# A change to a kernel

A Trainium2 kernel in raw Bass. Each change is traced through the code before it is run; then its result is given, and at the end why.

## The inputs

From the reference program:

~~~python
D_MODEL = 1024
BATCH = 1
SEQ = 256
DEPTH = 2
HEAD_DIM = 64
ATTN_SCALE = HEAD_DIM ** -0.5
SWA_HEADS = D_MODEL // 128
SWA_KV_HEADS = SWA_HEADS // 4
SWA_GROUP = SWA_HEADS // SWA_KV_HEADS
SWA_WINDOW = 128
SWA_BLOCK = 128
SC_WIDTH = D_MODEL // 2
SC_KSIZE = 3
MOBA_HEADS = D_MODEL // 128
MOBA_BLOCK = 256
MOBA_TOPK = 3
MOBA_QCHUNK = 32
N_ALIBI_HEADS = SWA_HEADS + MOBA_HEADS
FFN_HIDDEN = -(-8 * D_MODEL // (3 * 256)) * 256
ALPHA = (2 * DEPTH) ** 0.25
BETA = (8 * DEPTH) ** -0.25
LN_EPS = 1e-5
A_Q = SWA_HEADS * HEAD_DIM
A_KV = SWA_KV_HEADS * HEAD_DIM
C_QKV = MOBA_HEADS * HEAD_DIM
PROJ_SIZES = (A_Q, A_KV, A_KV,
              SC_WIDTH, SC_WIDTH, SC_WIDTH,
              C_QKV, C_QKV, C_QKV,
              D_MODEL, D_MODEL, D_MODEL)
PROJ_SPLITS = tuple(int(s) for s in np.cumsum(PROJ_SIZES)[:-1])
PROJ_WIDTH = int(sum(PROJ_SIZES))
GRID_W = 64
CTX_LEN = 256
N_MIXERS = 2
N_A_LAYERS = (DEPTH + 1) // 2
N_B_LAYERS = DEPTH // 2
CHUNK = 64
def setup_inputs(seed=0):
    out = dict(first_inputs(seed))
    for name, value in second_inputs(seed + 1).items():
        if name != "x":
            out[name + "_2"] = value
    return out
def setup_inputs(seed=0):
    import zlib
    import numpy as np
    out = dict(_drawn_inputs(seed))
    spreads = {}
    factors = {'attn_sinks': 8.0,
     'norm_mix_g_2': 5.526,
     'norm_ffn_g_2': 5.124,
     'final_norm_g_2': 2.714,
     'mlstm_conv_b_2': 8.0,
     'mlstm_igate_b_2': 8.0,
     'mlstm_head_norm_g_2': 8.0,
     'ret_group_norm_g_2': 8.0}
    for name, (base, spread) in spreads.items():
        noise = np.random.default_rng([zlib.crc32(name.encode()), seed]).standard_normal(out[name].shape)
        drawn = base * np.exp(spread * noise) if base else spread * noise
        out[name] = jnp.asarray(drawn.astype(out[name].dtype))
    for name, factor in factors.items():
        out[name] = (out[name] * factor).astype(out[name].dtype)
    return out
~~~

## The kernel

This version passes the check below. Parts that the changes do not touch are left out, as marked.

~~~python
import concourse.bass as bass
from concourse import mybir
from contextlib import ExitStack
F32 = mybir.dt.float32
U32 = mybir.dt.uint32
ALU = mybir.AluOpType
ACT = mybir.ActivationFunctionType
X_AXIS = mybir.AxisListType.X
P = 128
D = 1024
KT = D // P
SEQ = 256
TT = SEQ // P
DEPTH = 2
# ... lines 15 to 26 left out
EXPERTS = 16
# ... lines 28 to 35 left out
class BankPlan:
    REL, EV, TICK, HOLD = "rel", "ev", "tick", "hold"
# ... lines 38 to 41 left out
    def plan(self, stage, entries, times=1):
# ... lines 43 to 76 left out
    def full(self, stage, key, i=0):
        _, v, per, _, _ = self.units[stage, key]
        return i * per + v
    def free(self, stage, key, i=0):
        _, _, _, u, per = self.units[stage, key]
        return i * per + (u + 1)
    def emptied(self, stage, key, i=0):
# ... lines 84 to 89 left out
        ins.then_inc(self.sem, 1)
        self.n += 1
        self.eng.wait_ge(self.sem, self.n)
def view(ap, *dims):
    names = "abcd"[:len(dims)]
    return ap.rearrange(f"p ({' '.join(names)}) -> p {' '.join(names)}", **dict(zip(names[1:], dims[1:])))
def spread(ap, n):
    return ap.unsqueeze(2).to_broadcast([ap.shape[0], ap.shape[1], n])
BLOCK1_ONLY = False
OUT_STORES = 2
PAIRS = FFN_TILES // 2
SEVEN = (1, 6, 5, 2, 3, 7, 4)
FIRST = {"b": 0, "aq": 3, "cq": 4, "ck": 5, "cv": 6, "gb": 7, "ga": 9, "gc": 11, "ff": 13}
SEVENS = FIRST["ff"] + PAIRS
RUNS = (0, 4, 7, 9, 11, 13)
def product_banks(q):
    banks = (("A", (5, 6)), ("B", (3, 7)), ("C", (1, 2)), ("D", (4,)))
    return [banks[i] for i in (2, 0, 1, 3)] if q in RUNS else banks
STREAMS = 2
CTX, LAT = 0, 1
DV = D // HEADS
CONV_TAPS = 5
GROUPS = EXPERTS // 4
SPLIT = D // 4
def fwd_col(jt, it):
    return (0, 512, 896, 1152)[jt] + P * (it - jt)
def bwd_col(jt, it):
    return {(0, 0): 0, (0, 2): 128, (0, 3): 256, (1, 0): 384, (1, 1): 512, (1, 2): 640, (1, 3): 768,
            (2, 2): 896, (3, 2): 1024, (3, 3): 1152}[jt, it]
SEEN = [[(0,), (0, 1), (0, 1, 2), (0, 1, 2, 3)], [(0, 1), (1,), (0, 1, 2, 3), (0, 1, 3)]]
COL = [fwd_col, bwd_col]
BEFORE0 = [("o", 0, 0), ("o", 0, 1)]
BESIDE0 = {0: [("o", 0, 2), ("o", 0, 3)], 1: [("v", 1, 0)], 2: [("v", 1, 1)], 3: [("v", 1, 2)], 4: [("v", 1, 3)],
           5: [("o", 1, 0)], 6: [("o", 1, 1)], 7: [("o", 1, 2)]}
BEHIND0 = [("o", 1, 3)]
BESIDE1 = {0: [("kv", 6)], 1: [("kv", 7)], 2: [("g", 0, 2)], 4: [("g", 0, 3)], 6: [("g", 1, 2)],
           8: [("g", 1, 3)]}
def streams_of(layer):
    return (CTX, LAT) if layer == 0 else (LAT,)
def streams_back(layer, g):
    return (LAT, CTX) if layer == 0 and g == GROUPS - 1 else streams_of(layer)
def out_steps(tiles):
    R, last, steps = BankPlan.REL, tiles[-1], []
# ... lines 133 to 140 stand in the diff
        steps += [(kind, i, name)] + [BankPlan.TICK] * (name == "A")
    return steps + [BankPlan.REL] * (i % 2)
def unit_banks(i):
    banks = (("A", (5, 6)), ("B", (3, 7)), ("C", (1, 2)), ("D", (4,)))
    return [banks[n] for n in (2, 0, 1, 3)] if i == 0 else banks
def plan_second(banks):
    R = BankPlan.REL
    hT = [("hT", s, m) for s in (CTX, LAT) for m in range(4)]
    mix0 = list(hT)
    for i in range(4):
        mix0 += half_panel("qk", i)
    mix0 += [("gr",), ("rb",)]
    mix0 += [("v", 0, t) for t in range(4)] + [R] + BEFORE0 + [("rbb",), ("aT",)]
    for h in range(HEADS + 1):
        if h < HEADS:
            mix0 += [("s", h, 0), ("s", h, 1), ("s", h, 2)]
        for key in BESIDE0.get(h, ()):
            mix0 += [key] + [R] * (key[2] == 3)
        if h:
            mix0 += [("h", h - 1, i) for i in range(4)]
    mix0 += BEHIND0 + [R] + [("yT", k) for k in range(KT)]
    mix0 += out_steps(range(4))
    banks.plan("mix0", mix0)
    for m in (2, 3):
        banks.release[banks.stage_panels["mix0"][0] + m] = (banks.full("mix0", ("h", HEADS - 1, 3)), 0, 0)
    plan_moe(banks, 0)
    mix1 = [("hT", LAT, m) for m in range(4)]
    for n in range(2):
        mix1 += [("q", n, 0), ("q", n, 1), R] + [("hT", CTX, m) for m in range(4) if n == 0]
    for i in range(6):
        mix1 += half_panel("kv", i)
    for h in range(HEADS + 1):
        if h < HEADS:
            mix1 += [("s", h, 0), ("s", h, 1)]
        for key in BESIDE1.get(h, ()):
            mix1 += half_panel("kv", key[1]) if key[0] == "kv" else [key] + [R] * (key[2] == 3)
        if h:
            mix1 += [("o", h - 1)]
    mix1 += [("yT", m) for m in range(4)]
    mix1 += out_steps((2, 3))
    banks.plan("mix1", mix1)
    banks.release[banks.stage_panels["mix1"][0] + 4] = (banks.full("mix1", ("o", HEADS - 1)), 0, 0)
    plan_moe(banks, 1)
def expert_steps():
    steps = []
    for g in range(GROUPS):
        a = 4 * g
        steps += [("g", a)] + [("i", 0)] * (g == 0) + [("u", a)] + [("r", 0)] * (g == 0) + [("c", g - 1)] * (g > 0) + [("y", a), ("g", a + 1), ("u", a + 1)]
        steps += [("g", a + 2), ("y", a + 1), ("u", a + 2), ("g", a + 3), ("y", a + 2), ("u", a + 3)]
        steps += [("x", g + 1)] * (g + 1 < GROUPS) + [("y", a + 3)]
    return steps + [("c", GROUPS - 1)]
def besides(layer, kind, e):
    return (kind, e) == ("u", 1) or (layer, kind, e) == (1, "g", 1)
def plan_moe(banks, layer):
    R, EV = BankPlan.REL, BankPlan.EV
    src = streams_of(layer)
    gather = [("x", s, m) for m in range(2) for s in src]
    moe = [("lg",), ("afT",)] + [("gbc", s, n) for s in src for n in range(2)] + [("idx0",)] + gather
    banks.plan(f"moe{layer}", moe)
    order = []
    for kind, e in expert_steps():
        if kind in "guy" and besides(layer, kind, e):
            order += [BankPlan.TICK, (kind, e)]
        elif kind in "guy":
            order += [EV, (kind, e), R]
# ... lines 206 to 214 left out
def second_block(nc, ctx, banks, I, K, out, S):
# ... lines 216 to 219 left out
    ring, arena, ht, x, c, lnp, const, st = (S[n] for n in ("ring", "arena", "ht", "x", "c", "lnp", "const", "st"))
    ident, swap_mat, iota, tok_col, quad = (S[n] for n in ("ident", "swap_mat", "iota", "tok_col", "quad"))
    later_key, earlier_key, par, par2 = (S[n] for n in ("later_key", "earlier_key", "par", "par2"))
    mods = [S["mods_0"], S["mods_now"]]
    psum, pe_done, panel_in = S["psum"], S["pe_done"], S["panel_in"]
    one_col, rep_mat = const[:, 774:775], const[0:32, 776:904]
    router = view(S["par_both"][:, :], DEPTH, P)
    rtc, rt_bias = sb("rtc", [P, 3, KT, 32]), sb("rt_bias", [P, DEPTH, STREAMS, EXPERTS])
# ... lines 228 to 279 left out
    logit_T = arena[:, s0 + 1024:s0 + 1152]
    sil_e = view(arena[:, s0 + 1024:s0 + 2048], 2, HALF)
    rT = view(arena[:, 4096:8192], KT, 2 * SEQ)
# ... lines 283 to 301 left out
        return [arena[:, a:a + SEQ] for a in at]
    def kv_tile(i, h, s):
        if i < 4:
            return kT[:, 2 * i + h, SEQ * s:SEQ * s + SEQ]
        n = i // 2 - 2
        return view(rv[:, 2 * s + i % 2, HALF * n:HALF * n + HALF], 2, 2, P)[:, :, h, :]
    def as_tile(i, a):
        return a if i < 4 else view(a, 2, P)
    rsq = view(arena[:, 15360:15872], TT, 2, DV)
    logg, logg_t, mean = st[:, 80:96], st[:, 96:112], st[:, 128:144]
    mean_th, var_th = view(mean, TT, HEADS), view(st[:, 112:128], TT, HEADS)
    names = ("gain_loaded", "wg_loaded", "gbias_clear", "gbias_loaded", "router_loaded", "ret_loaded",
             "decay_loaded", "gain_free", "squares_ready", "ms_ready", "rms_ready", "xh_ready", "conv_ready", "silu_ready",
             "wg_ready", "abs_ready", "softplus_ready", "rows_ready", "mdiag_ready", "exp_w_ready", "w_ready",
             "yt_ready", "head_ss_ready", "head_ms_ready", "head_rms_ready", "og_ready", "diag_ready", "streams_ready",
             "shift_ready", "aff_exp_ready", "aff_ready", "block_ready", "back_ready",
             "hid_ready", "raw_ready", "logg_abs_ready", "logg_sp_ready", "logg_ready", "decay_ready",
             "kt_ready", "final_ready", "inv_ready", "half_ready", "tile_squares", "tile_ms", "tile_rms", "tile_inv",
             "tile_xh", "rtc_ready", "hT_sums_ready", "kv_sums_ready", "kv_first_ready", "h0_sums_ready",
             "qk_sums_ready", "qk_first_ready", "first_row_ready", "ctx_xh_ready",
             "lat_weighted", "key_swapped")
    Q = {n: sem(n) for n in names}
    gb_in = sem("gb_in")
    mods_rows = S["mods_rows"]
    rows_saved, rows_in = sem("rows_saved"), [sem(f"rows_in_{b}") for b in range(2)]
    side_in = [sem(f"side_in_{h}") for h in range(2)]
    side_g_in = [sem(f"side_g_in_{h}") for h in range(2)]
    def sync(sp, load_panel):
        n = [banks.stage_panels["mix0"][0]]
        def halves(src):
            v = src.rearrange("(h k p) n -> h p k n", h=2, p=P)
            return [(slice(4 * h, 4 * h + 4), v[h]) for h in range(2)]
        def load(width, parts):
            load_panel(n[0], width, parts)
            n[0] += 1
        def experts(layer):
            w = {k: I[f"moe_w_{m}_2"][layer] for k, m in (("g", "gate"), ("u", "up"), ("y", "down"))}
            matrices = [(kind, e) for kind, e in expert_steps() if kind in w]
            rest = [m for m in matrices if not besides(layer, *m)]
            def beside_gate(ks):
                rows = w["g"][1].rearrange("(p j) n -> p j n", p=P)
                for k in ks:
                    sp.dma_start(side_g[k], rows[:, k, :]).then_inc(side_g_in[k // 4], 16)
# ... lines 345 to 351 stand in the diff
                            sp.dma_start(part, rows[:, 4 * h + r * i:4 * h + r * i + r, :]).then_inc(side_in[h], 8 * r)
                    if layer == 1:
                        beside_gate((7,))
                    continue
                if (layer, kind, e) == (1, "y", 0):
                    sp.wait_ge(pe_done, banks.full("mix1", ("yT", 3)))
                    beside_gate(range(7))
                for h in range(2):
                    first, _, _ = banks.release[n[0] - RING]
                    sp.wait_ge(pe_done, first)
                    slot = n[0] % RING
                    sp.dma_start(view(ring[:, slot, :], PANEL // D, D), rows[:, 4 * h:4 * h + 4, :]
                                 ).then_inc(panel_in[slot], 32)
                    n[0] += 1
        wi = I["mlstm_w_in_2"][0]
        for m in (0, 1, 2, 4, 3, 5):
            load(HALF, halves(wi[:, HALF * m:HALF * m + HALF]))
        for m in range(2):
            load(HALF, halves(I["mlstm_w_out_2"][0][:, HALF * m:HALF * m + HALF]))
        experts(0)
        assert n[0] == banks.stage_panels["mix1"][0]
        for m in range(8):
            load(HALF, halves(I["ret_w_in_2"][0][:, HALF * m:HALF * m + HALF]))
        for m in range(2):
            load(HALF, halves(I["ret_w_out_2"][0][:, HALF * m:HALF * m + HALF]))
        experts(1)
        for t, ready in ((0, Q["first_row_ready"]), (1, Q["final_ready"])):
            sp.wait_ge(ready, 1)
            sp.dma_start(out[0, P * t:P * t + P, :], x[:, t, :]).then_inc(S["out_stored"], 16)
    def gpsimd(pool):
        for l in range(DEPTH):
            pool.dma_start(view(router[:, l, :], KT, EXPERTS),
                           I["moe_router_2"][l].rearrange("(k p) e -> p k e", p=P)).then_inc(Q["router_loaded"], 16)
        pool.wait_ge(Q["gbias_clear"], 1)
        pool.dma_start(wg32, I["mlstm_w_in_2"][0][:, 3072:3104].rearrange("(k p) n -> p k n", p=P)).then_inc(Q["wg_loaded"], 16)
        for m, name in enumerate(("igate", "fgate")):
            for d in range(2):
                r = 64 * m + 32 * d
                pool.dma_start(gate_bias[r:r + 8, :], I[f"mlstm_{name}_b_2"][0, d].rearrange("(h a) -> h a", a=1)
                               ).then_inc(Q["gbias_loaded"], 16)
        pool.dma_start(lnp[:, 0, :], I["mlstm_head_norm_g_2"].to_broadcast([P, D])).then_inc(Q["gain_loaded"], 16)
        pool.wait_ge(Q["rows_ready"], 1)
        pool.dma_start(head_rows, lf_rows[0:64, :]).then_inc(rows_saved, 16)
        pool.wait_ge(rows_saved, 16)
        by_head = head_rows.rearrange("(o d r) t -> o d r t", o=1, d=2)
        for h in range(HEADS):
            if h == 1:
                pool.wait_ge(pe_done, banks.full("mix0", ("aT",)))
# ... lines 400 to 402 left out
        pool.wait_ge(pe_done, banks.full("mix0", ("o", 1, 3)))
# ... lines 404 to 409 left out
        pool.wait_ge(pe_done, banks.full("mix1", ("hT", CTX, 3)))
        pool.dma_start(arena[:, 12288:14848], K["ret"]).then_inc(Q["ret_loaded"], 16)
        pool.dma_start(arena[:, 14848:15360], K["rope"]).then_inc(Q["ret_loaded"], 16)
        pool.wait_ge(pe_done, banks.full("mix1", ("g", 1, 3)))
        pool.dma_start(gb[:, LAT, :], mods_rows[1, 0:1, 0:D].to_broadcast([P, D])).then_inc(gb_in, 16)
        pool.wait_ge(pe_done, banks.full("exp1", ("g", 1)))
        pool.dma_start(c[:, 0, :], I["final_norm_g_2"].rearrange("(a d) -> a d", a=1).to_broadcast([P, D])
                       ).then_inc(Q["gain_loaded"], 16)
    def tensor(pe):
        mm, panel, state, transposes = nc.tensor.matmul, S["panel"], S["state"], S["transposes"]
        open_bank, wait_emptied = S["open_bank"], S["wait_emptied"]
# ... lines 421 to 470 left out
        bank = open_bank(pe, "mix0", ("gr",))
# ... lines 472 to 475 left out
        bank = open_bank(pe, "mix0", ("rb",))
# ... lines 477 to 515 left out
        bank = open_bank(pe, "mix0", ("rbb",))
# ... lines 517 to 519 left out
        bank = open_bank(pe, "mix0", ("aT",))
        for m, rows in enumerate((gate_rows, b_rows)):
            for t in range(4):
                last = nc.tensor.transpose(bank[:, 256 * m + 64 * t:256 * m + 64 * t + 64], rows[0:64, P * t:P * t + P],
                                           ident[0:64, 0:64])
# ... lines 525 to 534 left out
                    bank = open_bank(pe, "mix0", ("s", h, j))
                    mm(bank, k[:, P * j:P * j + P], q, start=True, stop=True).then_inc(pe_done, 1)
                bank = open_bank(pe, "mix0", ("s", h, 2))
                for j in range(2):
                    last = mm(bank[:, SEQ * j:SEQ * j + SEQ], k[:, SEQ + P * j:SEQ + P * j + P], q[:, SEQ:2 * SEQ],
                              start=True, stop=True)
                last.then_inc(pe_done, 1)
            beside("mix0", BESIDE0.get(h, ()))
            if h:
                w = wbuf[(h - 1) % 2]
                pe.wait_ge(Q["w_ready"], h)
                for i in range(4):
                    bank = open_bank(pe, "mix0", ("h", h - 1, i))
                    for d in range(2):
                        for j in SEEN[d][i]:
                            a = COL[d](j, i)
                            last = mm(bank[:, (DV + 1) * d:(DV + 1) * (d + 1)], w[d][:, a:a + P], va[:, j, h - 1, :],
                                      start=j == SEEN[d][i][0], stop=j == SEEN[d][i][-1])
                    last.then_inc(pe_done, 1)
        beside("mix0", BEHIND0)
        def turn_heads(layer, half):
            pe.wait_ge(Q["og_ready"], 2 * layer + half + 1)
            if layer == 0:
                for k in range(4 * half, 4 * half + 4):
                    transposes("mix0", ("yT", k), [og[:, t, P * k:P * k + P] for t in range(4)])
                for k in range(4 * half, 4 * half + 4):
                    wait_emptied(pe, "mix0", ("yT", k))
            else:
                for m in (2 * half, 2 * half + 1):
                    transposes("mix1", ("yT", m), [ry[:, t, P * k:P * k + P] for k in (2 * m, 2 * m + 1) for t in range(TT)])
                for m in (2 * half, 2 * half + 1):
                    wait_emptied(pe, "mix1", ("yT", m))
        def project_out(layer, lhs, tiles):
            stage, first, last_tile = f"mix{layer}", tiles[0], tiles[-1]
            base = 4 * layer
            begun = []
            turn_heads(layer, 0)
            slots = [panel(0, HALF), panel(0, HALF)]
            for n in range(2):
                bank = open_bank(pe, stage, ("wo", n, first))
                for k in range(4):
                    mm(bank, lhs[:, k, 0:P], slots[n][:, k, :], start=k == 0, stop=False)
                begun.append(bank)
# ... lines 578 to 585 stand in the diff
                    for t in some:
                        j = t - first
                        last = mm(bank[32 * j:32 * j + 32, 0:P], rtc[:, layer + t // 2, k, :], rT[:, k, P * t:P * t + P],
                                  start=k == 0, stop=k == KT - 1)
                return last
# ... lines 591 to 598 stand in the diff
                            pe.wait_ge(Q["streams_ready"], base + t - first)
                            raw_T(t - 1, 0)
                            raw_T(t - 1, 1)
# ... lines 602 to 613 stand in the diff
            for i in range(n):
                mm(bank, ident, const[:, 0:HALF], start=True, stop=True)
        def moe(layer):
# ... lines 617 to 626 stand in the diff
            gate_rows_bcast(stage, src, 4 * layer)
            keep_busy(stage, ("idx0",), 4 if layer else 3)
            bank = open_bank(pe, stage, ("idx0",))
            pe.wait_ge(Q["block_ready"], 2 * layer + 1)
            mm(bank[:, 0:P * len(src)], one_col[0:64, :].to_broadcast([64, P]),
               block_0[:, src[0]:, :].rearrange("p a b -> p (a b)"), start=True, stop=True).then_inc(pe_done, 1)
            def gather(stage, g, key):
                for m in range(2):
                    for s in src:
                        bank = open_bank(pe, stage, key + (s, m))
                        for k in range(4):
                            c0 = HALF * m + P * k
                            for t in range(TT):
                                last = mm(bank[:, P * k:P * k + P], xh[:, 2 * s + t, c0:c0 + P], pick[:, s, t, g, :],
                                          start=t == 0, stop=t == 1)
                        last.then_inc(pe_done, 1)
            def gathered(stage, key, m):
                for s in src:
                    wait_emptied(pe, stage, key + (s, m))
            wait_emptied(pe, stage, ("idx0",))
            pe.wait_ge(Q["tile_xh"], 4 * layer + len(tiles))
            gather(stage, 0, ("x",))
            stage = f"exp{layer}"
            n = len(src)
            def up(kind, e):
                bank = open_bank(pe, stage, (kind, e))
                for k in range(KT):
                    if k % 4 == 0:
                        if besides(layer, kind, e):
                            if kind == "g":
                                pe.wait_ge(side_g_in[k // 4], 64)
                            else:
                                pe.wait_ge(side_in[k // 4], 32 * (layer + 1))
                        else:
                            slot = panel(0, D)
                        if kind == "g" and e % 4 == 0:
                            if e:
                                gathered(stage, ("x", e // 4), k // 4)
                            else:
                                gathered(f"moe{layer}", ("x",), k // 4)
                    if not besides(layer, kind, e):
                        row = slot[:, k % 4, :]
                    elif kind == "g":
# ... lines 670 to 730 left out
        moe(0)
# ... lines 732 to 760 left out
                        a = SEQ * s + P * j
                        last = mm(bank[:, SEQ * j:SEQ * j + SEQ], kT[:, h, a:a + P], qT[:, h, :], start=True, stop=True)
                    last.then_inc(pe_done, 1)
            beside("mix1", BESIDE1.get(h, ()))
            if h:
                pe.wait_ge(Q["w_ready"], HEADS + h)
                bank = open_bank(pe, "mix1", ("o", h - 1))
                for i in range(TT):
                    m = 0
                    for s, e in ((CTX, 2), (LAT, 0)):
                        for j in range(2):
                            a = SEQ * j + P * i
                            last = mm(bank[:, P * i:P * i + P], dec[:, (h - 1) % 2, e, a:a + P],
                                      rv[:, 2 * s + j, DV * (h - 1):DV * h], start=m == 0, stop=m == 3)
                            m += 1
                last.then_inc(pe_done, 1)
        project_out(1, ryT, (2, 3))
        moe(1)
    def gate_diag_of(stage):
        return view(lflat[:, 0:2048], 4, 4, P)
    def head_out(h, i):
        return og[:, i, DV * h:DV * h + DV] if h >= 4 else yt[:, h % 2, i, :]
    def scalar(act):
        step, full_bank, wait_emptied = S["astep"], S["full_bank"], S["wait_emptied"]
        A = nc.scalar.activation
        def tile_ready(layer, t):
            for half in range(2):
                wait_emptied(act, f"exp{layer}", ("c", GROUPS - 1, t // 2, t % 2, half))
        def square(t, scratch):
            return A(scratch[:, t, :], tokens[t], ACT.Square, accum_out=ss[:, t:t + 1])
        def root(tiles, count):
            act.wait_ge(Q["ms_ready"], count)
            A(rs[:, tiles], rs[:, tiles], ACT.Sqrt).then_inc(Q["rms_ready"], 1)
        def rows(tiles, dst):
            for t in tiles:
                ins = A(dst[:, t, :], tokens[t], ACT.Copy, scale=rs[:, t:t + 1])
            ins.then_inc(Q["xh_ready"], 1)
        def tile_rows(layer, t, at):
            act.wait_ge(Q["tile_inv"], at)
            A(view(xh[:, t, :], KT, P), tokens[t].rearrange("a (p j) -> a j p", j=KT), ACT.Copy, scale=rs[:, t:t + 1]
              ).then_inc(Q["tile_xh"], 1)
        def tiles_in(layer, tiles):
            stage = f"mix{layer}"
# ... lines 804 to 809 stand in the diff
                act.wait_ge(Q["tile_ms"], at)
                A(rs[:, t:t + 1], rs[:, t:t + 1], ACT.Sqrt).then_inc(Q["tile_rms"], 1)
                if not last:
                    tile_rows(layer, t, at)
                    take(stage, ("rT", t, 0), rT[:, 0:4, P * t:P * t + P])
        def take(stage, key, dst, func=ACT.Copy, part=None, scale=1.0, i=0):
            bank, freed = full_bank(act, stage, key, i)
            bank = bank if part is None else bank[:, 0:part]
            if len(dst.shape) == 3:
                bank = view(bank, dst.shape[1], dst.shape[2])
            A(dst, bank, func, scale=scale).then_inc(freed, 1)
        def exchanged(dst, src, scale):
            for r in range(0, P, 32):
                ins = A(dst[r:r + 32], src[r ^ 32:(r ^ 32) + 32], ACT.Copy, scale=scale)
            return ins
        def modulated(stage, n, streams=(CTX, LAT)):
            for s in streams:
                for m in (0, 2):
                    bank, freed = full_bank(act, stage, ("hT", s, m))
                    for j in range(2):
                        k = 2 * m + j
                        ins = A(hT[:, k, SEQ * s:SEQ * s + SEQ], bank[:, SEQ * j:SEQ * j + SEQ], ACT.Identity,
                                scale=coef[:, n, s, k:k + 1], bias=shift_of(n, s, k))
                    ins.then_inc(freed, 1)
        def gates_out(stage, src, dst):
            for s in src:
                for n in range(2):
                    take(stage, ("gbc", s, n), dst[:, s, HALF * n:HALF * n + HALF])
        act.wait_ge(S["ctx_inv_ready"], DEPTH)
        rows((0, 1), xh0)
        act.wait_ge(S["x_ready"], TT * DEPTH + 1)
        square(2, xh0).then_inc(Q["squares_ready"], 1)
        root(slice(2, 4), 1)
        act.wait_ge(Q["inv_ready"], 1)
        rows((2,), xh0)
        modulated("mix0", 0)
        for i in range(4):
            if i:
                wait_emptied(act, "mix0", ("qk", i - 1, "C"))
            bank, _ = full_bank(act, "mix0", ("qk", i, "C"))
            A(qk_middle[0], bank[:, 0:SEQ], ACT.Copy).then_inc(Q["qk_first_ready"], 1)
            if i:
                silus(act, 2 * i - 2)
# ... lines 853 to 865 left out
        bank, freed = full_bank(act, "mix0", ("aT",))
        A(aT, view(bank[:, 0:256], 4, 64), ACT.Copy)
        step(A(em, view(bank[:, 256:512], 4, 64)[:, :, 0:40], ACT.Exp))
        A(st[:, 248:249], em[:, 0, 0:1], ACT.Copy).then_inc(freed, 1)
        wait_emptied(act, "mix0", ("aT",))
        for h in range(HEADS + 1):
            if h < HEADS:
                w = wbuf[h % 2]
                act.wait_ge(rows_in[h % 2], 16 * (h // 2 + 1))
                if h >= 2:
                    act.wait_ge(pe_done, banks.full("mix0", ("h", h - 2, 3)))
                for d in range(2):
                    act.wait_ge(Q["mdiag_ready"], 2 * h + d + 1)
                    for j in range(4):
                        bias = aT[:, j, 32 * d + h:32 * d + h + 1]
                        a = COL[d](j, j)
                        A(w[d][:, a:a + P], m_diag[:, d, P * j:P * j + P], ACT.Exp, bias=bias)
                        if d == 0 and j < 3:
                            A(w[d][:, a + P:a + P * (4 - j)], m_neg[h % 2][:, d, P * (j + 1):HALF], ACT.Exp, bias=bias)
                        elif d == 1 and j == 0:
                            A(w[d][:, P:3 * P], m_neg[h % 2][:, d, SEQ:HALF], ACT.Exp, bias=bias)
                        elif d == 1 and j == 1:
                            A(w[d][:, a - P:a], m_neg[h % 2][:, d, 0:P], ACT.Exp, bias=bias)
                            A(w[d][:, a + P:a + 3 * P], m_neg[h % 2][:, d, SEQ:HALF], ACT.Exp, bias=bias)
                        elif d == 1 and j == 3:
                            A(w[d][:, a - P:a], m_neg[h % 2][:, d, SEQ:SEQ + P], ACT.Exp, bias=bias)
                A(st[:, 249:250], em[:, 0, 0:1], ACT.Copy).then_inc(Q["exp_w_ready"], 1)
            for kind, n, t in BESIDE0.get(h, ()):
                if kind == "v":
                    value_out(n, t)
                else:
                    gate_out(n, t)
            if h == HEADS:
                act.wait_ge(Q["head_ms_ready"], 1)
                A(head_ss[:, :, 0:6], head_ss[:, :, 0:6], ACT.Sqrt).then_inc(Q["head_rms_ready"], 1)
            if h == HEADS:
                for kind, n, t in BEHIND0:
                    gate_out(n, t)
                for k in range(4):
                    take("mix0", ("yT", k), qk[:, k, :])
            if h:
                act.wait_ge(Q["yt_ready"], h)
                for i in range(4):
                    ins = A(sq_dump[:, :], head_out(h - 1, i), ACT.Square, accum_out=head_ss[:, i, h - 1:h])
                    if i < 3:
                        step(ins)
                ins.then_inc(Q["head_ss_ready"], 1)
                act.wait_ge(Q["head_ss_ready"], h)
        act.wait_ge(Q["head_ms_ready"], 2)
        A(head_ss[:, :, 6:8], head_ss[:, :, 6:8], ACT.Sqrt).then_inc(Q["head_rms_ready"], 1)
        for k in (4, 6):
            take("mix0", ("yT", k), qk[:, k, :])
        def moe(layer):
            src = streams_of(layer)
# ... lines 920 to 928 stand in the diff
            tile_rows(layer, tiles[-1], 4 * layer + len(tiles))
            gates_out(stage, src, gb_moe)
            def gathered(stage, key):
                for m, s in enumerate(src):
                    bank, freed = full_bank(act, stage, key + (s, 0))
                    for k in range(4):
                        ins = A((x_last if layer else x_four)[:, k, :, SLOTS * m:SLOTS * m + SLOTS], view(bank[:, P * k:P * k + P], 4, SLOTS),
                                ACT.Identity, scale=coef[:, 2 * layer + 1, s, k:k + 1],
                                bias=shift_of(2 * layer + 1, s, k))
                    ins.then_inc(freed, 1)
            gathered(stage, ("x",))
            stage = f"exp{layer}"
            width = SPLIT * len(src)
            for kind, e in expert_steps():
                if kind == "g":
                    bank, freed = full_bank(act, stage, ("g", e))
                    if e >= 2:
                        wait_emptied(act, stage, ("u", e - 2))
                    A(sil_e[:, e % 2, 0:width], bank[:, 0:width], ACT.Silu).then_inc(freed, 1)
                elif kind == "x":
                    gathered(stage, ("x", e))
            A(st[:, 242:243], rs[:, 2:3], ACT.Sqrt)
        moe(0)
        tile_ready(0, 2)
        square(2, xh1)
        tile_ready(0, 3)
        square(3, xh1).then_inc(Q["squares_ready"], 1)
        root(slice(2, 4), 2)
        act.wait_ge(Q["inv_ready"], 2)
        rows((2,), xh1)
        modulated("mix1", 2, (LAT,))
        for t in (0, 1):
            tile_ready(0, t)
            ins = square(t, xh1)
        ins.then_inc(Q["squares_ready"], 1)
        root(slice(0, 2), 3)
        act.wait_ge(Q["inv_ready"], 3)
        for t in (0, 1):
            ins = A(xh1[:, t, :], tokens[t], ACT.Copy, scale=rs[:, t:t + 1])
        ins.then_inc(Q["ctx_xh_ready"], 1)
        for n in range(2):
            for m in range(2):
# ... lines 971 to 976 left out
        def first_product(i):
# ... lines 978 to 980 left out
            A(kv_middle(i)[0], bank[:, 0:SEQ], ACT.Copy).then_inc(Q["kv_first_ready"], 1)
        act.wait_ge(Q["logg_abs_ready"], 1)
        step(A(logg_t, logg_t, ACT.Exp, scale=-1.0))
        A(logg_t, logg_t, ACT.Ln, bias=1.0).then_inc(Q["logg_sp_ready"], 1)
# ... lines 985 to 993 left out
        act.wait_ge(pe_done, banks.full("mix1", ("kv", 5, "D")))
        def ret_gate(n, t):
            take("mix1", ("g", n, t), rg[:, t - 2, HALF * n:HALF * n + HALF], ACT.Silu)
        for h in range(HEADS + 1):
            if h < HEADS:
                if h >= 2:
                    act.wait_ge(pe_done, banks.full("mix1", ("o", h - 2)))
                for m in range(4):
                    lg = logg[:, 8 * (m % 2) + h:8 * (m % 2) + h + 1]
                    ins = A(dec[:, h % 2, m, :], gaps[:, m, :], ACT.Exp, scale=lg)
# ... lines 1004 to 1012 left out
            if h:
                bank, freed = full_bank(act, "mix1", ("o", h - 1))
                A(ry[:, :, DV * (h - 1):DV * h], view(bank[:, 0:SEQ], TT, DV), ACT.Copy).then_inc(freed, 1)
# ... lines 1016 to 1020 left out
        moe(1)
# ... lines 1022 to 1027 left out
        A(x[:, 0, :], x[:, 0, :], ACT.Copy, scale=rs[:, 2:3]).then_inc(Q["first_row_ready"], 1)
# ... lines 1029 to 1036 left out
    def vector(dve):
        V = nc.vector
        step, full_bank, wait_emptied = S["vstep"], S["full_bank"], S["wait_emptied"]
# ... lines 1040 to 1062 left out
        def modulated(stage, n, streams=(CTX, LAT)):
# ... lines 1064 to 1071 left out
        def diagonals(stage, layer, part, src):
            buf = gate_diag_of(stage)
            for m, (s, n) in enumerate((s, n) for s in src for n in range(2)):
                if m >= buf.shape[1]:
                    dve.wait_ge(pe_done, banks.full(stage, ("gbc", src[(m - 2) // 2], m % 2)))
                col = mods[layer][:, 8 * part + 4 * n:8 * part + 4 * n + 4, 1 - s]
                TTo(buf[:, m % buf.shape[1]], ident.unsqueeze(1).to_broadcast([P, 4, P]), spread(col, P), ALU.mult
                    ).then_inc(Q["diag_ready"], 1)
        def tiles_out(layer, src, tiles, gates):
            stage = f"mix{layer}"
            step(V.memset(aff2, 0.0))
            dve.wait_ge(gb_in, 32 + 16 * layer)
            for t in tiles:
                at, last = 4 * layer + t - tiles[0] + 1, t == tiles[-1]
                def raw_out():
                    bank, freed = full_bank(dve, stage, ("rT", t, 1))
                    V.tensor_copy(rT[:, 4:8, P * t:P * t + P], view(bank, 4, P)).then_inc(freed, 1)
                for n in range(2):
                    bank, freed = full_bank(dve, stage, ("wo", n, t))
                    tmp = res_tmp[:, n, :]
                    TTo(tmp, bank, gates[:, t // 2, HALF * n:HALF * n + HALF], ALU.mult).then_inc(freed, 1)
                    wait_emptied(dve, stage, ("wo", n, t))
# ... lines 1094 to 1153 left out
        V.memset(rtc[:, :, :, :], 0.0)
# ... lines 1155 to 1158 left out
        for i, l in enumerate((0, 0, 1)):
            ins = TTo(rtc[:, i, :, 0:EXPERTS], view(router[:, l, :], KT, EXPERTS), spread(rt_coef[:, i, :], EXPERTS), ALU.mult)
# ... lines 1161 to 1165 left out
        def second_sums():
            dve.wait_ge(pe_done, banks.full("mix0", ("qk", 1, "A")) + 1)
# ... lines 1168 to 1216 left out
        bank, freed = full_bank(dve, "mix0", ("gr",))
        TS(gate_rows, bank, gate_bias, None, ALU.add).then_inc(freed, 1)
        wait_emptied(dve, "mix0", ("gr",))
        bank, freed = full_bank(dve, "mix0", ("rb",))
        for s in (CTX, LAT):
            ins = TTo(rt_diag[:, :, s, :], ident[0:EXPERTS, 0:EXPERTS].unsqueeze(1).to_broadcast([EXPERTS, DEPTH, EXPERTS]),
# ... lines 1223 to 1244 left out
        bank, freed = full_bank(dve, "mix0", ("rbb",))
# ... lines 1246 to 1337 left out
        def moe(layer):
# ... lines 1339 to 1341 left out
            stage = f"moe{layer}"
            bank, freed = full_bank(dve, stage, ("lg",))
# ... lines 1344 to 1346 left out
            wait_emptied(dve, stage, ("lg",))
            for s in src:
                rows = view(logit, 4, EXPERTS)[:, 2 * s:2 * s + 2, :]
                ins = TTo(rows, rows, rt_bias[:, layer, s, :].unsqueeze(1).to_broadcast([P, 2, EXPERTS]), ALU.add)
# ... lines 1351 to 1373 left out
            own = view(ident[0:64, 0:64], STREAMS, 32)[:, s0:, :]
# ... lines 1375 to 1403 left out
            def slots_known():
                bank, freed = full_bank(dve, stage, ("rep",))
                for w in range(2):
                    rows = view(bank[:, 64 * w:64 * w + 64], STREAMS, 8, 4)[:, :, 0:4, :]
                    ins = TTo(sel_m, rows, quad.unsqueeze(1).unsqueeze(1).to_broadcast([P, 2, 4, 4]), ALU.mult)
# ... lines 1409 to 1423 left out
            for s in src:
                for n in range(2):
                    wait_emptied(dve, f"moe{layer}", ("gbc", s, n))
# ... lines 1427 to 1482 left out
        moe(0)
# ... lines 1484 to 1487 left out
        def key_value_sums(n):
            n_panel = banks.stage_panels["mix1"][0] + 2 + n
            dve.wait_ge(panel_in[n_panel % RING], 32 * (n_panel // RING + 1))
            if n:
                dve.wait_ge(pe_done, banks.full("mix1", ("kv", 2 * n - 1, "A")) + 1)
# ... lines 1493 to 1614 left out
        bank, freed = full_bank(dve, "mix1", ("yT", 3))
# ... lines 1616 to 1618 left out
        moe(1)
# ... lines 1620 to 1628 left out
def program(nc, I, K, out):
    banks = BankPlan()
    R, EV = BankPlan.REL, BankPlan.EV
# ... lines 1632 to 1635 left out
    def sevens(q, count=1):
        steps = []
        for n in range(q, q + count):
            for name, _ in product_banks(n):
                steps += [("sv", n, name)] + [BankPlan.TICK] * (name == "A")
            steps += [R]
        return steps
    def branch(kind):
        return [(f"m{kind}", m) for m in range(4)] + [R]
    layer = [(BankPlan.HOLD, BANKS - 1, ("adaG",))] + [("xT", t, m) for t in range(TT) for m in range(2)]
    layer += sevens(FIRST["b"]) + [("par",)] + sevens(FIRST["b"] + 1, 3)
    layer += [("ak",), ("av",), R, EV] + [("sa", h) for h in range(HEADS)]
# ... lines 1648 to 1651 left out
    layer += [("wo", c) for c in SEVEN] + [R, R]
    layer += [("x1T", 0, 0), ("x1T", 0, 1), ("ada", 0), R, ("ada", 1), R, ("x1T", 1, 0), ("x1T", 1, 1), ("ada", 2), R]
    for p in range(PAIRS):
        layer += sevens(FIRST["ff"] + p)
        layer += {0: [("adaT", 0)], 1: [("adaT", 1)], 2: [("adaT", 2)], 6: [("adaG",), R], 8: [("adaGT",)]}.get(p, [])
    layer += [EV] * 4 + [("dn", c) for c in SEVEN] + [R]
    layer += [R, ("ada", 3), R, ("ada", 10), R, ("ada", 11), R, ("adaT", 3), ("adaT", 10), ("adaT", 11)]
# ... lines 1659 to 1667 left out
    with ctx:
# ... lines 1669 to 1673 left out
        arena = sb("arena", [P, 16384])
# ... lines 1675 to 1680 left out
        ident, swap_mat = const[:, 0:128], const[:, 128:256]
# ... lines 1682 to 1770 left out
        pe_done = sem("pe_done")
# ... lines 1772 to 1795 left out
        S = dict(locals())
# ... lines 1797 to 1808 left out
        def open_bank(pe, stage, key, i=0):
            b = banks.bank(stage, key)
            pe.wait_ge(bank_free[b], banks.free(stage, key, i))
            return psum[:, b, :]
        def full_bank(eng, stage, key, i=0):
            eng.wait_ge(pe_done, banks.full(stage, key, i))
            b = banks.bank(stage, key)
            return psum[:, b, :], bank_free[b]
        def wait_emptied(eng, stage, key, i=0):
            eng.wait_ge(bank_free[banks.bank(stage, key)], banks.emptied(stage, key, i))
        S.update(open_bank=open_bank, full_bank=full_bank, wait_emptied=wait_emptied)
# ... lines 1820 to 1822 left out
        def layer_panels(l):
            def cols(name, off=0, n=HALF):
                return n, halves(w_in[l][:, COLS[name] + off:COLS[name] + off + n])
            def rows(src, k0, k1):
# ... lines 1827 to 1830 left out
            def branch_rows(name):
                return rows(I[name][l], 0, 4)
# ... lines 1833 to 1868 left out
            for d in range(6):
                yield rows(I["w_ffn_down"][l], 4 * d, min(4 * d + 4, FFN_TILES))
# ... lines 1871 to 1874 left out
        def _(sp):
            def load_panel(n, width, parts):
                if n >= RING:
                    first, _, _ = banks.release[n - RING]
                    sp.wait_ge(pe_done, first)
                slot = view(ring[:, n % RING, :], PANEL // width, width)
                if n == 0:
                    (low, low_src), (high, high_src) = parts
                    sp.dma_start(slot[:, low], low_src).then_inc(first_half_in, 16)
                    for m in range(2):
                        k = high.start + 2 * m
                        sp.dma_start(slot[:, k:k + 2], high_src[:, 2 * m:2 * m + 2, :]).then_inc(panel_in[0], 16)
                    return
                for where, src in parts:
                    where = where if isinstance(where, tuple) else (slice(0, P), where)
                    sp.dma_start(slot[where], src).then_inc(panel_in[n % RING], 32 // len(parts))
            for t in range(TT):
                sp.dma_start(x[:, t, :], I["x"][0, P * t:P * t + P, :]).then_inc(x_loaded[t], 16)
# ... lines 1893 to 1897 left out
            if second:
                second["sync"](sp, load_panel)
            else:
                sp.wait_ge(x_ready, 6)
                sp.dma_start(out[0].rearrange("(t p) d -> p t d", p=P), x[:, :, :]).then_inc(out_stored, 16)
            sp.wait_ge(out_stored, OUT_STORES * 16)
        @block.gpsimd
        def _(pool):
            for dst, at, src in par_parts[4:]:
                pool.dma_start(dst[at:at + src.shape[0], :], src).then_inc(par_rest_loaded, 16)
            for l in range(DEPTH):
# ... lines 1909 to 1915 left out
                pool.wait_ge(pe_done, banks.full("layer", ("sv", FIRST["ff"] - 1, "D"), l))
# ... lines 1917 to 1937 left out
                pool.wait_ge(pe_done, banks.full("layer", ("sv", SEVENS - 1, "D"), l))
# ... lines 1939 to 1942 left out
        def _(pe):
# ... lines 1944 to 1951 left out
            def transposes(stage, key, tiles, i=0):
                bank = open_bank(pe, stage, key, i)
                for m, src in enumerate(tiles):
                    last = nc.tensor.transpose(bank[0:src.shape[1], 128 * m:128 * m + src.shape[0]], src,
                                               ident[0:src.shape[0], 0:src.shape[0]])
# ... lines 1957 to 1959 left out
            for l in range(DEPTH):
# ... lines 1961 to 2030 left out
                nc.tensor.transpose(bank[:, 0:128], par_rows, ident)
                nc.tensor.transpose(bank[:, 128:216], par2_rows[0:88, :], ident[0:88, 0:88]).then_inc(pe_done, 1)
# ... lines 2033 to 2114 left out
                for c in SEVEN:
                    bank = open_bank(pe, "layer", ("wo", c), l)
# ... lines 2117 to 2195 left out
        def _(act):
            act.dma_start(ident, K["const"][:, 0:128]).then_inc(const_loaded, 16)
# ... lines 2198 to 2202 left out
            for l in range(DEPTH):
                def take(key, dst, func=ACT.Copy, part=None):
# ... lines 2205 to 2216 left out
                def first_product(q):
# ... lines 2218 to 2220 left out
                    A(middle(q)[0], view(bank[:, 0:SEQ], 2, P), ACT.Copy).then_inc(first_ready, 1)
# ... lines 2222 to 2245 left out
                A(ak, bank[:, 0:SEQ], ACT.Copy)
                for g in range(2):
                    last = A(ak_swapped[64 * g:64 * g + 64, :], bank[64 - 64 * g:128 - 64 * g, 0:SEQ], ACT.Copy)
# ... lines 2249 to 2254 left out
                A(sink_e[:, 0:1], sink_e[:, 0:1], ACT.Copy).then_inc(exp_ready["a"], 1)
# ... lines 2256 to 2276 left out
                for c, part in ((1, part_1), (5, part_5[0])):
                    take(("wo", c), part, part=HALF)
# ... lines 2279 to 2305 left out
        def _(dve):
# ... lines 2307 to 2320 left out
            for l in range(DEPTH):
                def weight_sums(q):
# ... lines 2323 to 2326 left out
                    if q == FIRST["ga"]:
                        dve.wait_ge(pe_done, banks.full("layer", ("pta", 7), l))
                    elif q not in (0, FIRST["ff"]):
                        dve.wait_ge(pe_done, banks.full("layer", ("sv", q - 1, "A"), l) + 1)
# ... lines 2331 to 2447 left out
                def logits(kind, z, dist, slopes):
# ... lines 2449 to 2461 left out
                logits("a", za, dist_a, SLOPES[0:8])
# ... lines 2463 to 2480 left out
                logits("c", zc, dist_c, SLOPES[8:16])
# ... lines 2482 to 2536 left out
                def ada_columns():
                    bank, freed = full_bank(dve, "layer", ("adaGT",), l)
                    for n in range(2):
                        for h in range(2):
                            q = 2 * n + h
                            rows = view(bank[:, 0:SEQ], 2, P)[:, :, 32 * q:32 * q + 6].rearrange("p j a -> p a j")
                            ins = V.tensor_copy(view(mods_now[:, 16:40, n], 6, 2, 2)[:, :, h, :], rows)
# ... lines 2544 to 2553 left out
                dve.wait_ge(pe_done, banks.full("layer", ("ptc", 7), l))
# ... lines 2555 to 2601 left out
                first_half("wo")
                second_half("wo", 0, ln1_loaded, x1_ready)
# ... lines 2604 to 2663 left out
                dve.wait_ge(pe_done, banks.full("layer", ("sv", SEVENS - 1, "D"), l))
# ... lines 2665 to 2740 left out
    arrays, I, K = {}, {}, {}
# ... lines 2742 to 2744 left out
        I[name] = nc.dram_tensor(f"in_{name}", a.shape, mybir.dt.from_np(a.dtype), kind="ExternalInput").ap()
# ... lines 2746 to 2752 left out
~~~

## The check

Each version is built for the chip and then run in the instruction-level simulator with its race detector on. The run must end, and the outputs must be finite and agree with the reference within bounds. A version can fail by a data race, a semaphore race, a deadlock, NaN or inf, wrong values, a read of memory that it has not written, or a refusal by the build. The simulator fills memory that was never written with NaN and refuses most reads of bytes that still belong to an earlier tile. The race detector takes semaphore waits and drains, with what follows from them, as order. Queue order serves between TensorE's matmuls and transposes, except in the row-tile case below; on another engine it does not order a compute instruction's write after an earlier compute instruction's read, whatever the distance. It also counts as data races, when nothing orders them, two engines on one PSUM bank and 32-partition quadrant, reads included; two matmuls from different row tiles of one tiling mode into one bank and quadrant; and two Pool instructions in which different Q7 cores both read or both write the same 16 partitions, the cores being counted from each operand's start partition. A wait on an engine's compute instruction covers its earlier compute instructions. Most reads of SBUF or PSUM bytes last written under another tensor's name are refused, padding included.

## Change 1, to the kernel above

~~~diff
--- before.py
+++ after.py
@@ -133,8 +133,8 @@
     for t in tiles:
         if t != tiles[0]:
             steps += [("rT", t - 1, 0), ("rT", t - 1, 1)]
-        steps += [("wo", 0, t)] + [R] * (t == last) + [("wo", 1, t)] + [R] * (t == last)
-    return steps + [("rT", last, 0), ("rT", last, 1), ("lgT",)]
+        steps += [("wo", 0, t)] + [R, ("lgT",)] * (t == last) + [("wo", 1, t)] + [R] * (t == last)
+    return steps + [("rT", last, 0), ("rT", last, 1)]
 def half_panel(kind, i):
     steps = []
     for name, _ in unit_banks(i):
@@ -345,7 +345,7 @@
             for kind, e in rest[:3] + [("u", 1)] + rest[3:]:
                 rows = w[kind][e].rearrange("(p j) n -> p j n", p=P)
                 if besides(layer, kind, e):
-                    sp.wait_ge(pe_done, banks.full(f"mix{layer}", ("lgT",)))
+                    sp.wait_ge(pe_done, banks.full(f"moe{layer}", ("lg",)))
                     for h in range(2):
                         r = 4 // len(side[h])
                         for i, part in enumerate(side[h]):
@@ -578,8 +578,8 @@
             turn_heads(layer, 1)
             def raw_T(t, m):
                 transposes(stage, ("rT", t, m), [tokens[t][:, P * k:P * k + P] for k in range(4 * m, 4 * m + 4)])
-            def route(bank, some, ks):
-                for k in ks:
+            def route(bank, some):
+                for k in range(KT):
                     if k % 4 == 0:
                         for t in some:
                             wait_emptied(pe, stage, ("rT", t, k // 4))
@@ -591,8 +591,7 @@
             for t in tiles:
                 for n in range(2):
                     if n and t == last_tile:
-                        logits = open_bank(pe, stage, ("lgT",))
-                        route(logits, tiles[:-1], range(KT))
+                        route(open_bank(pe, stage, ("lgT",)), tiles[:-1]).then_inc(pe_done, 1)
                     bank = begun[n] if t == first else open_bank(pe, stage, ("wo", n, t))
                     for k in range(4 if t == first else 0, KT):
                         if k == 4 and n == 0 and t != first:
@@ -602,12 +601,20 @@
                         a = P * (t - first)
                         last = mm(bank, lhs[:, k, a:a + P], slots[n][:, k, :], start=k == 0, stop=k == KT - 1)
                     last.then_inc(pe_done, 1)
+            rows = 32 * len(tiles) - 32
+            wait_emptied(pe, stage, ("lgT",))
+            logits = open_bank(pe, f"moe{layer}", ("lg",))
+            nc.tensor.transpose(logits[:, 0:rows], logit_T[0:rows, :], ident[0:rows, 0:rows])
             pe.wait_ge(Q["half_ready"], base + len(tiles))
             raw_T(last_tile, 0)
             pe.wait_ge(Q["streams_ready"], base + len(tiles))
             raw_T(last_tile, 1)
-            route(logits, tiles[-1:], range(4))
-            route(logits, tiles[-1:], range(4, KT)).then_inc(pe_done, 1)
+            for k in range(KT):
+                if k % 4 == 0:
+                    wait_emptied(pe, stage, ("rT", last_tile, k // 4))
+                last = mm(logits[:, rows:rows + 32], rT[:, k, P * last_tile:P * last_tile + P],
+                          rtc[:, layer + last_tile // 2, k, :], start=k == 0, stop=k == KT - 1)
+            last.then_inc(pe_done, 1)
         project_out(0, qk, (0, 1, 2, 3))
         def keep_busy(stage, key, n):
             bank = open_bank(pe, stage, key)
@@ -617,10 +624,6 @@
             src = streams_of(layer)
             tiles = (0, 1, 2, 3) if layer == 0 else (2, 3)
             stage = f"moe{layer}"
-            rows = 32 * len(tiles)
-            wait_emptied(pe, f"mix{layer}", ("lgT",))
-            bank = open_bank(pe, stage, ("lg",))
-            nc.tensor.transpose(bank[:, 0:rows], logit_T[0:rows, :], ident[0:rows, 0:rows]).then_inc(pe_done, 1)
             keep_busy(stage, ("afT",), 2)
             pe.wait_ge(Q["aff_ready"], layer + 1)
             transposes(stage, ("afT",), [aff2[:, t, :] for t in range(TT)])
@@ -804,6 +807,9 @@
             for t in tiles:
                 at, last = 4 * layer + t - tiles[0] + 1, t == tiles[-1]
                 if last:
+                    rows = 32 * len(tiles) - 32
+                    bank, freed = full_bank(act, stage, ("lgT",))
+                    A(logit_T[0:rows, :], bank[0:rows, 0:P], ACT.Copy).then_inc(freed, 1)
                     take(stage, ("rT", t, 0), rT[:, 0:4, P * t:P * t + P])
                 act.wait_ge(Q["streams_ready"], at)
                 A(xh[:, t, :], tokens[t], ACT.Square, accum_out=ss[:, t:t + 1]).then_inc(Q["tile_squares"], 1)
@@ -920,9 +926,6 @@
             tiles = (0, 1, 2, 3) if layer == 0 else (2, 3)
             stage = f"moe{layer}"
             tiles_in(layer, tiles)
-            rows = 32 * len(tiles)
-            bank, freed = full_bank(act, f"mix{layer}", ("lgT",))
-            A(logit_T[0:rows, :], bank[0:rows, 0:P], ACT.Copy).then_inc(freed, 1)
             act.wait_ge(Q["shift_ready"], layer + 1)
             lv = logit[:, 16 * tiles[0]:64]
             A(lv, lv, ACT.Exp).then_inc(Q["aff_exp_ready"], 1)
~~~

### Trace

1. The diff, hunk by hunk.
 - `out_steps`: `("lgT",)` moves from the end to between the first `R` and `("wo", 1, last)`. This alters the bank assignment and `pe_done` counts in mix0 and mix1.
 - `sync`: the side load waits for `("lg",)` of the moe stage instead of `("lgT",)`.
 - `route`: loses `ks`, now runs all KT.
 - PE loop: the lgT group covers `tiles[:-1]` only and increments `pe_done` itself.
 - PE tail: waits for lgT to be emptied, opens lg, transposes `logit_T[0:rows]` into columns 0:rows, does the two last raw transposes, then 8 matmuls into columns rows:rows+32.
 - PE `moe`: its old lg transpose goes.
 - ACT `tiles_in`: copies lgT to `logit_T` before the last tile's rT.
 - ACT `moe`: its old copy goes.

2. Does the `pe_done` order match the plan? Layer 0, t = 3: the planned order is rT(2,0), rT(2,1), wo(0,3), lgT, wo(1,3), rT(3,0), rT(3,1), then lg from moe0. PE issues raw_T(2,0) and raw_T(2,1) within wo(0,3) at k == 4, then wo(0,3) increments. At n = 1, `route(...).then_inc(pe_done, 1)` runs, then wo(1,3), then the two raw_T(3, ·), then the last matmul. That is one increment per unit in the planned order. The bare transpose into lg adds none. Layer 1 with tiles (2, 3) gives the same suffix. Counts match.

3. Panel releases: the first `R` stays right after wo(0, last), the second right after wo(1, last), whose count now includes lgT. Slot 0 is last read by wo(0, last), slot 1 by wo(1, last). lgT reads `rtc` and `rT`, no ring slot. Closed.

4. Does `open_bank(..., ("lg",))` before the two raw_T units wait on something that comes later? Counting back from lg: rT(3,1), rT(3,0), wo(1,3), lgT, wo(0,3), rT(2,1), rT(2,0), wo(1,2). The planner body is left out. Were the banks handed out in turn over seven or eight, the previous holder would be rT(2,0) or wo(1,2), both emptied without rT(3, ·). The printed lines show no reuse of rT(3, ·)'s bank. No cycle is shown.

5. Can `wait_emptied(pe, stage, ("lgT",))` hang? ACT frees it at the top of the last iteration of `tiles_in`. Just before, ACT did `tile_rows(layer, 2, at)`, which waits for `tile_inv`, then `take` of rT(2,0). PE's own `route` for tiles[:-1] waits for rT(2,0) to be emptied at k = 0, before it posts lgT. So ACT's progress through tile 2 was already required before this point, and the DVE work behind it cannot depend on rT(3, ·). The new ACT wait needs only lgT full, already posted. The second wait, for `half_ready`, needs DVE on wo(0,3), posted before the tail. No cycle.

6. Written bytes. Layer 0: `route` writes partitions 32j..32j+31 for j = 0, 1, 2, so 0..95, columns 0..127. ACT reads `bank[0:96, 0:P]`; rows = 32·4 − 32 = 96. Layer 1: j = 0, rows = 32. Nothing unwritten is read. The transpose reads exactly `logit_T[0:rows]` after `wait_emptied`, whose increment sits on the ACT copy itself.

7. Layout of the last tile. Before, the transpose put logit row 32j+e at column 32j+e, tokens on partitions. Now for j = 3, `mm(out, rT[:, k, tokens], rtc[:, layer + 1, k, :])` computes lhsT.T @ rhs, [128 tokens, 32], at columns 96:128; in layer 1 at 32:64, with rtc index 1 + 1 = 2. The rtc index is the expression `layer + t // 2` as in `route`. The 16 padding columns come from rtc's `V.memset(rtc..., 0.0)`, so finite zeros. Contraction is 128 rows in fp32 over k = 0..7, the same products. Values agree up to rounding.

8. Does the `start=True` matmul harm the transposed columns in the same bank? The Trainium skill's PSUM page states that `first_mm` clears bits, not data, over the bank and written quadrants. Nothing accumulates on columns 0:rows later. The eight matmuls share one group with no other writer of that bank between them, since raw_T(3, ·) were issued before k = 0 and have other units. Data survive.

9. Row tiles. Layer 1's transpose has contraction 32, a small row tile at row 0; the later matmul uses all 128 rows. The check counts different row tiles of one tiling mode; these are different modes and disjoint columns. Layer 0's K = 96 transpose: the printed 88-row transpose uses a likewise non-power row count. Both operands start at partition 0, output is 128 partitions by 96 or 32 fp32, inside one bank. Legal.

10. PSUM conflicts: ACT reads the lgT bank while PE runs wo(1,3), a different live unit. lgT's last matmul carries the increment, and the TensorE page of the Trainium skill says matmuls complete in program order, so all three column tiles are complete. DVE reads lg only after its full count, posted by the last of the eight matmuls.

11. Side load. Old point: after the last rT read, but before the transpose of `logit_T`. New point: lg full follows all rT reads, all wo reads and the `logit_T` read. It is strictly later. The SP queue has only expert panels before it, `rest[:3]`, and lg needs none of them. No cycle.

12. `logit_T` is written earlier: formerly after wo(1, last) and the last rT reads, now after only wo(0, last) plus the lgT group. Does `arena[:, s0+1024:s0+1152]` overlap `lhs` (qk or ryT), still read by wo(1, last), or `res_tmp`, still used by DVE? rT is 4096:8192; `s0`, qk, ryT and `res_tmp` are in left-out lines, so neither overlap is shown. rT itself was live with the old copy pending, and nothing printed places `logit_T` there. The heads' sources og and ry were read by `turn_heads`, before any last-tile group, so those reads are covered by lgT full. This stays the one open exposure.

13. Python names: in `tiles_in` the local `rows` shadows the helper `rows(tiles, dst)`, but the printed body calls `tile_rows`, a separate function using no `rows`. In `project_out`, `rows` and `logits` are local and assigned before use. The removed moe lines leave `bank` reassigned by `keep_busy` and later opens.

14. Weighing: counts, waits, layout, PSUM state and the side load all close. The riskiest new access is the early ACT write of `logit_T`; its order to the transpose closes with `wait_emptied(pe, stage, ("lgT",))`, while its order to wo(1, last) and DVE rests on a placement not printed. A data race there would be the first failure if any. The forecast is a pass.

Verdict before the run: it passes the check (chance of passing: 77 in 100).

### Result

The version passed the check. It also gave the right result on a Trainium2 chip.

## Why change 1 passed

A near version failed with a data race:

~~~text
RaceCondition: Single-core race (core 0)
WRITE(arena) without proper synchronization with prior op READ(arena) which is PE instruction #4474, but this WRITE is only synchronized with PE instructions through #4472. The current op is SDMA packets on HWDGE queue of SP (qSPDynamicHW) engines 0,1,2,3,4,5,6,7,8,9,10,11,12,13,14,15 (#217 on engine 0).
Prior Instruction I-6384 :  PE Matmult out=[dt.float32@psum_set+96:[[4096, 128], [1, 32]]] in=[dt.float32@rtc_set+288:[[768, 128], [1, 32]], dt.float32@arena_set+4992:[[16384, 128], [1, 128]]] start_tensor_calc=False stop_tensor_calc=False tile_size=(128, 128) tile_position=(0, 0) 
[cut]
~~~

From that version to this one:

~~~diff
--- before.py
+++ after.py
@@ -346,5 +346,5 @@
                 rows = w[kind][e].rearrange("(p j) n -> p j n", p=P)
                 if besides(layer, kind, e):
-                    sp.wait_ge(pe_done, banks.full(f"mix{layer}", ("rT", 3, 1)))
+                    sp.wait_ge(pe_done, banks.full(f"moe{layer}", ("lg",)))
                     for h in range(2):
                         r = 4 // len(side[h])
~~~

The place most easily broken is the SP side load. `lgT` now covers only `tiles[:-1]`, and the last tile's eight matmuls, which read `rT[:, k, P * last_tile:...]`, come after it and after `("rT", 3, 1)`. The passing version waits on `banks.full(f"moe{layer}", ("lg",))`. That count is posted by `last.then_inc(pe_done, 1)` on the k = 7 matmul, behind every `rT` read.

The near version waits for `("rT", 3, 1)`, which covers PE work through the last raw transposes but none of the eight matmuls behind them. Its message names an SP DMA write of `arena` against PE #4474, synchronized only through #4472. The read is at `arena_set+4992`: 4992 − 4096 = 896 = 512 + 384, which is k = 1 of tile 3 in `rT`. `rtc_set+288` = 256 + 32 is index 1, k = 1, and the output at column 96 is `rows` in layer 0. So some of the side load lands on `rT` while the last tile is being routed. The allocation of `side` is not printed; the overlap comes from the message.

The deciding rule is from the check: a wait on an engine's compute instruction covers its earlier compute instructions, never later ones. Before the change, the wait on `lgT` was enough because its increment sat on the last tile's final matmul.

The trace in hindsight. The forecast was right. Step 11 decided it: "lg full follows all rT reads". Step 11 also says the SP queue "has only expert panels before it"; in layer 0 the 6 `mlstm_w_in_2` and 2 `mlstm_w_out_2` panels precede too. Step 12's "rT itself was live with the old copy pending" gives no cover for the new copy: the old copy waited for `lgT`, posted by the last matmul reading `rT`, so it ran after every `rT` read, while the new copy can run before the last tile's reads. Step 13's "`bank` reassigned by `keep_busy`" is false: that `bank` is local to `keep_busy`. Step 4 supposed a bank rotation; step 5's needs of `half_ready` and step 12's placement of `logit_T` rested on left-out lines. The pass settles these for this version: no cycle, and no race from the earlier write.

To carry over. When part of a group's matmuls moves behind a later unit, recheck every DMA wait that guarded their source buffer: where it waits on the matmuls' engine and nothing else orders the DMA, it must name a unit whose increment sits on the last reader or behind it on that engine, not the last unit that fed the buffer.
